# Vector-queue reordering from the output projection into the second feed-forward: residuals, weight splitting and the first gate/up scales

A Trainium2 kernel in raw Bass, reviewed for correctness before it was run.

## The reference

~~~python
import jax, jax.numpy as jnp
from jax import lax
import numpy as np
D_MODEL = 1024
BATCH = 1
SEQ = 512
DEPTH = 1
N_META = 16
ATT_HEADS = 8
ATT_KV_HEADS = 2
ATT_HEAD_DIM = 64
ATT_REP = ATT_HEADS // ATT_KV_HEADS
WINDOW = 128
BLOCK = 128
GLA_HEADS = 4
GLA_DK = 64
GLA_DV = 128
GLA_RANK = 16
GLA_TAU = 16.0
GLA_CHUNK = 64
N_DIR = 2
ATT_WIDTH = ATT_HEADS * ATT_HEAD_DIM
ATT_KV_WIDTH = ATT_KV_HEADS * ATT_HEAD_DIM
GLA_QK_WIDTH = GLA_HEADS * GLA_DK
GLA_WIDTH = GLA_HEADS * GLA_DV
MIX_WIDTH = ATT_WIDTH + GLA_WIDTH
PROJ_WIDTHS = (ATT_WIDTH, ATT_KV_WIDTH, ATT_KV_WIDTH, GLA_QK_WIDTH, GLA_QK_WIDTH, GLA_WIDTH, GLA_WIDTH, N_DIR * GLA_RANK)
IN_WIDTH = sum(PROJ_WIDTHS)
SPLIT_POINTS = tuple(int(v) for v in np.cumsum(PROJ_WIDTHS)[:-1])
D_FF = 2816
LN_EPS = 1e-5
DN_ALPHA = (2.0 * DEPTH) ** 0.25
DN_BETA = (8.0 * DEPTH) ** -0.25
kernel_name = "hymba_swa_gla_macaron_deepnorm_encoder"
def layer_norm(x, g, b):
    xf = x.astype(jnp.float32)
    mu = jnp.mean(xf, axis=-1, keepdims=True)
    xc = xf - mu
    var = jnp.mean(xc * xc, axis=-1, keepdims=True)
    return (xc * lax.rsqrt(var + LN_EPS) * g + b).astype(x.dtype)
def swiglu(h, w_gate, w_up, w_down):
    return (jax.nn.silu(h @ w_gate) * (h @ w_up)) @ w_down
def alibi_slopes():
    return np.array([2.0 ** (-8.0 * (i + 1) / ATT_HEADS) for i in range(ATT_HEADS)], np.float32)
def window_attention(q, k, v, sink):
    b, t = q.shape[:2]
    s = t - N_META
    nb = s // BLOCK
    G, R, Dh = ATT_KV_HEADS, ATT_REP, ATT_HEAD_DIM
    slopes = jnp.asarray(alibi_slopes()).reshape(G, R)
    sink = sink.reshape(G, R).astype(jnp.float32)
    q = q.reshape(b, t, G, R, Dh) * (Dh ** -0.5)
    qm, qr = q[:, :N_META], q[:, N_META:]
    km, kr = k[:, :N_META], k[:, N_META:]
    vm, vr = v[:, :N_META], v[:, N_META:]
    def band(z):
        zp = jnp.pad(z, ((0, 0), (BLOCK, BLOCK), (0, 0), (0, 0))).reshape(b, nb + 2, BLOCK, G, Dh)
        zb = jnp.concatenate([zp[:, :-2], zp[:, 1:-1], zp[:, 2:]], axis=2)
        return jnp.moveaxis(zb, 1, 0)
    qb = jnp.moveaxis(qr.reshape(b, nb, BLOCK, G, R, Dh), 1, 0)
    kb, vb = band(kr), band(vr)
    rel = jnp.arange(3 * BLOCK)[None, :] - BLOCK - jnp.arange(BLOCK)[:, None]
    in_win = jnp.abs(rel) <= WINDOW
    band_bias = -slopes[:, :, None, None] * jnp.abs(rel).astype(jnp.float32)
    key_idx = (jnp.arange(nb)[:, None] - 1) * BLOCK + jnp.arange(3 * BLOCK)[None, :]
    key_ok = (key_idx >= 0) & (key_idx < s)
    def block_fn(args):
        qn, kn, vn, okn = args
        s_band = jnp.einsum('bqgrd,bkgd->bgrqk', qn, kn) + band_bias
        s_band = jnp.where(in_win & okn[None, :], s_band, -jnp.inf)
        s_meta = jnp.einsum('bqgrd,bmgd->bgrqm', qn, km)
        s_sink = jnp.broadcast_to(sink[None, :, :, None, None], s_band.shape[:-1] + (1,))
        p = jax.nn.softmax(jnp.concatenate([s_band, s_meta, s_sink], axis=-1), axis=-1)
        return (jnp.einsum('bgrqk,bkgd->bqgrd', p[..., :3 * BLOCK], vn)
                + jnp.einsum('bgrqm,bmgd->bqgrd', p[..., 3 * BLOCK:3 * BLOCK + N_META], vm))
    o_real = lax.map(block_fn, (qb, kb, vb, key_ok))
    o_real = jnp.moveaxis(o_real, 0, 1).reshape(b, s, ATT_WIDTH)
    k_mq = jnp.concatenate([km, kr[:, :BLOCK]], axis=1)
    v_mq = jnp.concatenate([vm, vr[:, :BLOCK]], axis=1)
    qpos = jnp.arange(N_META)
    kpos = jnp.arange(N_META + BLOCK)
    rel_m = kpos[None, :] - qpos[:, None]
    is_meta_key = (kpos < N_META)[None, :]
    ok_m = is_meta_key | (jnp.abs(rel_m) <= WINDOW)
    bias_m = jnp.where(is_meta_key, 0.0, -slopes[:, :, None, None] * jnp.abs(rel_m).astype(jnp.float32))
    s_m = jnp.where(ok_m, jnp.einsum('bqgrd,bkgd->bgrqk', qm, k_mq) + bias_m, -jnp.inf)
    s_m_sink = jnp.broadcast_to(sink[None, :, :, None, None], s_m.shape[:-1] + (1,))
    p_m = jax.nn.softmax(jnp.concatenate([s_m, s_m_sink], axis=-1), axis=-1)
    o_meta = jnp.einsum('bgrqk,bkgd->bqgrd', p_m[..., :-1], v_mq).reshape(b, N_META, ATT_WIDTH)
    return jnp.concatenate([o_meta, o_real], axis=1)
def gla_direction(q, k, v, lg, inclusive):
    b, l = q.shape[:2]
    nc = l // GLA_CHUNK
    def chunks(z):
        return z.reshape(b, nc, GLA_CHUNK, GLA_HEADS, z.shape[-1]).transpose(1, 0, 3, 2, 4)
    qc, kc, vc, gc = chunks(q), chunks(k), chunks(v), chunks(lg)
    bc = jnp.cumsum(gc, axis=-2)
    ti = jnp.arange(GLA_CHUNK)
    mask = (ti[:, None] >= ti[None, :]) if inclusive else (ti[:, None] > ti[None, :])
    def step(state, xs):
        qn, kn, vn, bn = xs
        o_inter = jnp.einsum('bhtd,bhde->bhte', qn * jnp.exp(bn), state)
        decay = jnp.exp(jnp.where(mask[:, :, None], bn[:, :, :, None, :] - bn[:, :, None, :, :], -jnp.inf))
        a = jnp.einsum('bhtd,bhsd,bhtsd->bhts', qn, kn, decay)
        o = o_inter + jnp.einsum('bhts,bhse->bhte', a, vn)
        b_last = bn[:, :, -1:, :]
        state = (state * jnp.exp(b_last[:, :, 0, :])[..., None]
                 + jnp.einsum('bhsd,bhse->bhde', kn * jnp.exp(b_last - bn), vn))
        return state, o
    state0 = jnp.zeros((b, GLA_HEADS, GLA_DK, GLA_DV), jnp.float32)
    _, o = lax.scan(step, state0, (qc, kc, vc, bc))
    return o.transpose(1, 0, 3, 2, 4).reshape(b, l, GLA_HEADS, GLA_DV)
def gla_mixer(q, k, v, g, z, w2, bias, norm_g):
    b, t = q.shape[:2]
    z = z.reshape(b, t, N_DIR, GLA_RANK)
    lg = jax.nn.log_sigmoid(jnp.einsum('btnr,nrk->btnk', z, w2) + bias) / GLA_TAU
    lead = GLA_CHUNK - N_META
    pad = ((0, 0), (lead, 0), (0, 0), (0, 0))
    def prep(a, d):
        return jnp.pad(a.reshape(b, t, GLA_HEADS, d), pad)
    qh = prep(q * (GLA_DK ** -0.5), GLA_DK)
    kh = prep(k, GLA_DK)
    vh = prep(v, GLA_DV)
    lf = prep(lg[:, :, 0], GLA_DK)
    lb = prep(lg[:, :, 1], GLA_DK)
    o_f = gla_direction(qh, kh, vh, lf, True)
    o_b = jnp.flip(gla_direction(jnp.flip(qh, 1), jnp.flip(kh, 1), jnp.flip(vh, 1), jnp.flip(lb, 1), False), 1)
    o = (o_f + o_b)[:, lead:]
    o = o * lax.rsqrt(jnp.mean(o * o, axis=-1, keepdims=True) + LN_EPS) * norm_g
    return o.reshape(b, t, GLA_WIDTH) * jax.nn.silu(g)
def token_mixer(h, w_in, attn_sink, gla_w2, gla_b, gla_norm_g, w_out):
    b, t = h.shape[:2]
    proj = (h @ w_in).astype(jnp.float32)
    aq, ak, av, gq, gk, gv, gg, gz = jnp.split(proj, SPLIT_POINTS, axis=-1)
    o_att = window_attention(aq.reshape(b, t, ATT_HEADS, ATT_HEAD_DIM),
                             ak.reshape(b, t, ATT_KV_HEADS, ATT_HEAD_DIM),
                             av.reshape(b, t, ATT_KV_HEADS, ATT_HEAD_DIM), attn_sink)
    o_gla = gla_mixer(gq, gk, gv, gg, gz, gla_w2, gla_b, gla_norm_g)
    return jnp.concatenate([o_att, o_gla], axis=-1).astype(h.dtype) @ w_out
def setup_inputs(seed: int = 0) -> dict:
    key = jax.random.key(seed)
    ks = jax.random.split(key, 24)
    nrm = jax.random.normal
    f32 = jnp.float32
    def gain(k, shape):
        return 1.0 + 0.02 * nrm(k, shape, f32)
    def small(k, shape, s=0.02):
        return s * nrm(k, shape, f32)
    return {
        'x': nrm(ks[0], (BATCH, SEQ, D_MODEL), f32),
        'meta_tokens': nrm(ks[1], (N_META, D_MODEL), f32),
        'ln_in_g': gain(ks[2], (D_MODEL,)),
        'ln_in_b': small(ks[3], (D_MODEL,)),
        'ffn1_ln_g': gain(ks[4], (DEPTH, D_MODEL)),
        'ffn1_ln_b': small(ks[5], (DEPTH, D_MODEL)),
        'ffn1_w_gate': nrm(ks[6], (DEPTH, D_MODEL, D_FF), f32) * D_MODEL ** -0.5,
        'ffn1_w_up': nrm(ks[7], (DEPTH, D_MODEL, D_FF), f32) * D_MODEL ** -0.5,
        'ffn1_w_down': nrm(ks[8], (DEPTH, D_FF, D_MODEL), f32) * (D_FF ** -0.5 * DN_BETA),
        'w_in': nrm(ks[9], (DEPTH, D_MODEL, IN_WIDTH), f32) * D_MODEL ** -0.5,
        'attn_sink': small(ks[10], (DEPTH, ATT_HEADS), 0.5),
        'gla_gate_w2': nrm(ks[11], (DEPTH, N_DIR, GLA_RANK, GLA_QK_WIDTH), f32) * GLA_RANK ** -0.5,
        'gla_gate_b': small(ks[12], (DEPTH, N_DIR, GLA_QK_WIDTH), 0.1),
        'gla_norm_g': gain(ks[13], (DEPTH, GLA_DV)),
        'w_out': nrm(ks[14], (DEPTH, MIX_WIDTH, D_MODEL), f32) * (MIX_WIDTH ** -0.5 * DN_BETA),
        'mix_ln_g': gain(ks[15], (DEPTH, D_MODEL)),
        'mix_ln_b': small(ks[16], (DEPTH, D_MODEL)),
        'ffn2_w_gate': nrm(ks[17], (DEPTH, D_MODEL, D_FF), f32) * D_MODEL ** -0.5,
        'ffn2_w_up': nrm(ks[18], (DEPTH, D_MODEL, D_FF), f32) * D_MODEL ** -0.5,
        'ffn2_w_down': nrm(ks[19], (DEPTH, D_FF, D_MODEL), f32) * (D_FF ** -0.5 * DN_BETA),
        'ffn2_ln_g': gain(ks[20], (DEPTH, D_MODEL)),
        'ffn2_ln_b': small(ks[21], (DEPTH, D_MODEL)),
    }
def reference(x, meta_tokens, ln_in_g, ln_in_b, ffn1_ln_g, ffn1_ln_b, ffn1_w_gate, ffn1_w_up, ffn1_w_down,
              w_in, attn_sink, gla_gate_w2, gla_gate_b, gla_norm_g, w_out, mix_ln_g, mix_ln_b,
              ffn2_w_gate, ffn2_w_up, ffn2_w_down, ffn2_ln_g, ffn2_ln_b):
    b = x.shape[0]
    meta = jnp.broadcast_to(meta_tokens[None].astype(x.dtype), (b, N_META, D_MODEL))
    h = layer_norm(jnp.concatenate([meta, x], axis=1), ln_in_g, ln_in_b)
    for i in range(DEPTH):
        h = layer_norm(DN_ALPHA * h + 0.5 * swiglu(h, ffn1_w_gate[i], ffn1_w_up[i], ffn1_w_down[i]),
                       ffn1_ln_g[i], ffn1_ln_b[i])
        h = layer_norm(DN_ALPHA * h + token_mixer(h, w_in[i], attn_sink[i], gla_gate_w2[i], gla_gate_b[i],
                                                  gla_norm_g[i], w_out[i]),
                       mix_ln_g[i], mix_ln_b[i])
        h = layer_norm(DN_ALPHA * h + 0.5 * swiglu(h, ffn2_w_gate[i], ffn2_w_up[i], ffn2_w_down[i]),
                       ffn2_ln_g[i], ffn2_ln_b[i])
    return h[:, N_META:]
_drawn_inputs = setup_inputs
def setup_inputs(seed=0):
    import zlib
    import numpy as np
    out = dict(_drawn_inputs(seed))
    spreads = {}
    factors = {'attn_sink': 25.626,
     'gla_gate_b': 6.229,
     'gla_norm_g': 23.912,
     'mix_ln_g': 2.828,
     'mix_ln_b': 2.817,
     'ffn2_ln_g': 8.71,
     'ffn2_ln_b': 8.111}
    for name, (base, spread) in spreads.items():
        noise = np.random.default_rng([zlib.crc32(name.encode()), seed]).standard_normal(out[name].shape)
        drawn = base * np.exp(spread * noise) if base else spread * noise
        out[name] = __import__('jax').numpy.asarray(drawn.astype(out[name].dtype))
    for name, factor in factors.items():
        out[name] = (out[name] * factor).astype(out[name].dtype)
    return out
~~~

## The kernel before

This version passed the check below.

Parts that the change does not touch are left out, as marked.

~~~python
import itertools
from contextlib import ExitStack
import numpy as np
import concourse.bass as bass
from concourse import mybir
F32 = mybir.dt.float32
F16 = mybir.dt.float16
I32 = mybir.dt.int32
ALU = mybir.AluOpType
ACT = mybir.ActivationFunctionType
AX = mybir.AxisListType
LARGEST = bass.bass_isa.ReduceOp.max
P = 128
D_MODEL, SEQ, N_META = 1024, 512, 16
T = SEQ + N_META
HALF = T // 2
KD = D_MODEL // P
D_FF = 2816
KF = D_FF // P
HEADS, GROUPS, DH = 8, 2, 64
REP = HEADS // GROUPS
WINDOW = BLOCK = 128
NB = SEQ // BLOCK
G_HEADS, DK, DV, RANK, TAU = 4, 64, 128, 16, 16.0
N_DIR = 2
PAIRS = G_HEADS * DK // P
CH = 88
NCH = T // CH
MID = CH // 2
EPS = 1e-5
ALPHA = 2.0 ** 0.25
NEG = -1e30
EXP_LIMIT = 40.0 * TAU
SINK_COL = N_META
KEYS = T + 1
S_MID = N_META + 1 + 3 * BLOCK
S_END = N_META + 1 + 2 * BLOCK
C_G = [0, 16, 32, 48]
C_B = [8, 24, 40, 56]
C_NORM = 64
C_GATE = 65
C_SINK = 69
N_PAR = C_SINK + HEADS
N_GU, N_DN = KF, KD
IN_COLS = [N_DIR * RANK + 2 * P] + [2 * P] * 8
N_IN, N_OUT = len(IN_COLS), KD // 2
GU = [0, N_GU + N_DN + N_IN + N_OUT]
DN = [GU[0] + N_GU, GU[1] + N_GU]
IN0 = DN[0] + N_DN
OUT0 = IN0 + N_IN
GU_COLS = 2 * KD * P
DN_COLS = KF * P
OUT_COLS = KD * 2 * P
SLOT = DN_COLS
N_CONST = 5
N_TOK = SEQ // P
PRODUCTS = ((0, 0), (1, 0), (0, 1))
EXP_MASK = 0x7F800000
EXP_ONE = float(1 << 23)
EXP_TOP = 14
XF_GU, XF_IN, XF_INQ, XF_FOUND = [0, 2], 1, 3, 4
KF_A = KF - 6
N_FULL = 5
DN_ORDER = [0, 1, 2, 5, 3, 4, 6, 7]
DN_AT = [DN_ORDER.index(q) for q in range(N_DN)]
FULL = {1: N_FULL, 2: 2, 3: N_FULL}
N_RES = 2 * N_DN - N_FULL
RES = {1: 0, 2: N_RES, 3: N_RES + 2 * KD - FULL[2]}
LN_DONE = {1: 0, 2: 2 * KD, 3: 4 * KD}
X_DONE = {0: 0, 1: KD, 2: 3 * KD}
HID, HID_B, MIX = [0, 3], [1, 4], 2
N_FOUND = 5
N_XF = XF_FOUND + N_FOUND
N_SUM = KD - 2
SQ_DONE = {1: 0, 2: KD + 1, 3: 2 * (KD + 1)}
SUMS = {1: 0, 2: KD, 3: KD + N_SUM + KD - 1 - FULL[2]}
NORM_SUMS = [0, 2]
NORM_STEPS = 6
B_STEPS = 9
def slopes():
    return [2.0 ** (-8.0 * (i + 1) / HEADS) for i in range(HEADS)]
def build(nc, x_in, meta_in, params, rel_in, head_in, ident_in, masks_in, reset_in, w2_in,
          gate, up, down, w_in, w_out, out):
    with ExitStack() as ctx:
        def sb(name, shape, dt=F32):
            return ctx.enter_context(nc.sbuf_tensor(name, shape, dt))
        def sem(name):
            return ctx.enter_context(nc.semaphore(name))
        PS = ctx.enter_context(nc.psum_tensor("PS", [P, 8, 512], F32))
        H = sb("H", [P, KD, T])
        X = sb("X", [P, KD, T])
# ... lines 92 to 168 left out
        V = part("X", [P, PAIRS, N_DIR, T])
# ... lines 170 to 184 left out
        PT = [part(pool, [P, GROUPS, 4, REP * BLOCK]) for pool in ("X", "big")]
# ... lines 186 to 194 left out
        N_UNIT = NB * REP
# ... lines 196 to 205 left out
        SUM, MEAN, VAR, ROOT = range(4)
        META = N_TOK
# ... lines 208 to 250 left out
        w_max = sem("w_max")
        w_all = sem("w_all")
        w_scale = sem("w_scale")
        w_hi = sem("w_hi")
# ... lines 255 to 343 left out
        Z = N_DIR * RANK
        TILES = ([("z", 0, 0, 0)] + [("gk", i, 0, Z + P * i) for i in range(PAIRS)] + [("gq", i, 1, P * i) for i in range(PAIRS)]
                 + [("gv", i, 2 + i // NCH, 0) for i in range(2 * NCH)] + [("g", i, 4 + i // 2, P * (i % 2)) for i in range(G_HEADS)]
                 + [("aq", i, 6 + i // 2, P * (i % 2)) for i in range(REP)] + [("ak", 0, 8, 0), ("av", 0, 8, P)])
        GK, GQ, GV, GG, AQ, AK, AV = 1, 3, 5, 5 + 2 * NCH, 9 + 2 * NCH, 13 + 2 * NCH, 14 + 2 * NCH
        EARLY = [0, 4, 2, 6]
        LAST_OF = [max(n for n, t in enumerate(TILES) if t[2] == c) for c in range(N_IN)]
        GATES = [(j, d) for j in range(PAIRS) for d in range(N_DIR)]
        UNITS = [(n, j) for n in range(NB) for j in range(REP)]
# ... lines 353 to 391 left out
        def _(sp):
# ... lines 393 to 404 left out
            for f in range(2):
                for m in range(2):
                    if f:
                        sp.wait_ge(w_ready, GU[f] + m - 1)
                        load_gu(f, m, (GU[f] + m) % 2)
                with sp.Fori(0, (N_GU - 2) // 2) as i:
                    for t in range(2):
                        sp.wait_ge(w_ready, GU[f] + 1 + t + 2 * i)
                        load_gu(f, 2 * i + 2 + t, (GU[f] + t) % 2)
                for n, q in enumerate(DN_ORDER):
                    sp.wait_ge(w_ready, DN[f] + n - 1)
# ... lines 416 to 429 left out
        def _(pe):
# ... lines 431 to 524 left out
            def gu_half(m, h, between):
                pe.wait_ge(w_ready, GU[1] + m + 1)
                pe.wait_ge(hid_done, KF + m + 1)
                for n, (a, b) in enumerate(itertools.product(range(KD if m == 0 else 2), range(2 if m == 0 else KD))):
# ... lines 529 to 531 left out
                    for wp, xp in PRODUCTS:
                        if m == 0 and g == 0 and wp == 0:
                            pe.wait_ge((x_hi, x_ready)[xp], ln_tile(2, KD * h + k) + 1)
                        mm = nc.tensor.matmul(acc_half(1, 4 * m + 2 * g, h), wsp[:, (GU[1] + m) % 2, wp, (g * KD + k) * P:(g * KD + k + 1) * P],
                                              xs[:, xp, k, token_half(2, h)],
                                              start=k == 0 and wp + xp == 0, stop=k == KD - 1 and xp == 1)
                if h:
                    mm.then_inc(gu_ready, 1)
            def ffn(f):
                if f == 0:
                    for m in range(2):
                        gu_tile(GU[f] + m, (GU[f] + m) % 2, m, m, f, first=m == 0)
                else:
                    gu_half(0, 0, (4, lambda: mean(2, 1)))
# ... lines 546 to 548 left out
                with pe.Fori(0, (N_GU - 2) // 2) as i:
                    for t in range(2):
                        gu_tile(GU[f] + 2 + t + 2 * i, (GU[f] + t) % 2, 2 * i + 2 + t, t, f)
                pe.wait_ge(hid_done, 2 + KF * (f + 1) - 1)
                L = 2 * f + 1
# ... lines 554 to 911 left out
        def _(act):
# ... lines 913 to 935 left out
            def start_tokens():
# ... lines 937 to 956 left out
                for k in range(KD):
                    if k == 5:
                        split_hi(GU[0] + 1, 1, GU_COLS)
                    x = PS[:, 4 + k % 4, 0:SEQ]
                    act.wait_ge(tok_turned, k + 1)
# ... lines 962 to 993 left out
            def ffn(f):
                for m in range(2):
                    c = GU[f] + m
                    if m:
                        split_hi(c + 1, (c + 1) % 2, GU_COLS)
                    silu_tile(c, c % 2, m, m, f)
                with act.Fori(0, (KF_A - 2) // 2) as i:
                    for t in range(2):
                        c, slot = GU[f] + 2 + t + 2 * i, (GU[f] + t) % 2
                        split_hi(c + 1, 1 - slot, GU_COLS)
                        silu_tile(c, slot, 2 * i + 2 + t, t, f)
# ... lines 1005 to 1014 left out
                def chunk_hi(m):
                    c = GU[f] + m
                    split_hi(c, c % 2, GU_COLS if m < KF else DN_COLS)
                def silu(m):
                    c = GU[f] + m
                    silu_tile(c, c % 2, m, m % 2, f)
                chunk_hi(17)
# ... lines 1022 to 1268 left out
            act.wait_ge(res_ready, RES[2] + 2)
            split_hi(GU[1], GU[1] % 2, GU_COLS)
            layer_norm_squares(2, 0)
            act.wait_ge(res_ready, RES[2] + 4 + KD - FULL[2])
            split_hi(GU[1] + 1, (GU[1] + 1) % 2, GU_COLS)
            layer_norm_rest(2, 0)
            layer_norm_squares(2, 1)
# ... lines 1276 to 1278 left out
        def _(dve):
# ... lines 1280 to 1295 left out
            def fold_squares(L):
# ... lines 1297 to 1300 left out
                for i, n in enumerate((2, 1)):
                    a, b = squares[:, 0:n, 0:w], squares[:, n:2 * n, 0:w]
                    dve.wait_ge(sq_folded, at + i + 1)
                    nc.vector.tensor_tensor(a, a, b, ALU.add).then_inc(sq_folded, 1)
            def half_rstd(L, h):
                t = token_half(L, h)
                dve.wait_ge(std_ready, 2 * (L - 1) + h + 1)
                nc.vector.reciprocal(rstd[:, t], std[:, t]).then_inc(rstd_ready, 1)
            def half_norm(L, h, first, last):
                t = token_half(L, h)
                def lo(k):
# ... lines 1312 to 1342 left out
            def split(c, slot, cols, xf=None, used=None):
                chunk_scale(c, slot, xf, used)
                chunk_lo(c, slot, cols)
            def chunk_scale(c, slot, xf=None, used=None):
                one = slice(slot, slot + 1)
                dve.wait_ge(w_all, c + 1)
                scale_of(call[:, one], cexp[:, one], cneg[:, one], wscale[:, one], winv[:, one], w_scale, 4 * c)
                if used is not None:
                    dve.wait_ge(proj_done, used)
                if xf is not None:
                    out_scale_of(c, slot, xf)
            def chunk_lo(c, slot, cols):
                one = slice(slot, slot + 1)
                dve.wait_ge(w_hi, c + 1)
                nc.vector.scalar_tensor_tensor(wsp[:, slot, 1, 0:cols], stage[:, slot, 0:cols], wscale[:, one],
                                               wsp[:, slot, 0, 0:cols], ALU.mult, ALU.subtract).then_inc(w_ready, 1)
            def out_scale_of(c, slot, xf):
                dve.wait_ge(w_scale, 4 * c + 4)
                nc.vector.tensor_tensor(oscale[:, slot:slot + 1], winv[:, slot:slot + 1], xinv[:, xf:xf + 1],
# ... lines 1362 to 1365 left out
                                               tokens(f, tmp_a[:, s, :]), ALU.mult, ALU.mult).then_inc(hid_done, 1)
            def down_residual(f, q, h=None):
                L = 2 * f + 1
                i = q if h != 1 else q + N_DN - N_FULL
                s = i % 2
                dve.wait_ge(out_scale, DN[f] + DN_AT[q] + 1)
                dve.wait_ge(out_scale_b, N_DN * f + DN_AT[q] + 1)
                def part(ap):
                    return tokens(f, ap) if h is None else ap[:, token_half(L, h)]
                def sums(bank):
                    return acc(f, bank) if h is None else PS[:, bank, 0:ln_width(L)]
                bank = 2 * s if h is None else 1 + s
                dve.wait_ge(res_ready, RES[L] + i + 1)
                nc.vector.scalar_tensor_tensor(part(X[:, q, :]), sums(bank), dscale[:, q:q + 1], part(H[:, q, :]),
                                               ALU.mult, ALU.add).then_inc(res_a, 1)
                dve.wait_ge(res_a, N_RES * f + i + 1)
                dve.wait_ge(res_ready_b, N_RES * f + i + 1)
                nc.vector.scalar_tensor_tensor(part(X[:, q, :]), sums(4 + bank), dscale_b[:, q:q + 1], part(X[:, q, :]),
                                               ALU.mult, ALU.add).then_inc(res_done, 1)
                if h is None and q:
                    add_tile(L, q)
                elif h is not None and q < KD - 1:
                    add_half(L, q, h)
            def out_residual(n, h=None):
                i = n if h != 1 else n + KD - FULL[2]
                dve.wait_ge(res_ready, RES[2] + i + 1)
                src = acc(1, 2 * (n % 2)) if h is None else PS[:, 4 * h + 2 * (n % 2), 0:SEQ // 2]
                t = slice(N_META, T) if h is None else token_half(2, h)
                nc.vector.scalar_tensor_tensor(X[:, n, t], src, dscale[:, n // 2:n // 2 + 1], H[:, n, t],
                                               ALU.mult, ALU.add).then_inc(res_done, 1)
                if h is None and n:
                    add_tile(2, n)
                elif h is not None and n < KD - 1:
                    add_half(2, n, h)
            def out_max(i):
                c = OUT0 + i
                chunk_max(c, c % 2, c // 2, OUT_COLS if i < N_OUT else GU_COLS)
            def out_scale_found(i):
                c = OUT0 + i
                dve.wait_ge(w_scale, 4 * c + 4)
                nc.vector.tensor_tensor(dscale[:, i:i + 1], winv[:, c % 2:c % 2 + 1],
                                        xinv[:, XF_FOUND + MIX:XF_FOUND + MIX + 1], ALU.mult).then_inc(out_scale, 1)
            def out_weight_scale(i):
                c = OUT0 + i
                chunk_scale(c, c % 2, XF_GU[1] if i >= N_OUT else None)
                if i < N_OUT:
                    out_scale_found(i)
            def out_weight_lo(i):
                c = OUT0 + i
                if i >= N_OUT:
                    chunk_lo(c, c % 2, GU_COLS)
                    return
                dve.wait_ge(w_hi, c + 1)
                nc.vector.scalar_tensor_tensor(w_out_view(i, 1), stage[:, c % 2, 0:OUT_COLS].rearrange("p (k n) -> p k n", k=KD),
                                               wscale[:, c % 2:c % 2 + 1], w_out_view(i, 0), ALU.mult, ALU.subtract).then_inc(w_ready, 1)
            def back_scale(i, share):
                one = slice(i, i + 1)
                dve.wait_ge(h_all, i + 1)
                scale_of(hall[:, one], hexp[:, one], hneg[:, one], hscale[:, one], hinv[:, one], h_step, 4 * i)
                dve.wait_ge(h_step, 4 * i + 4)
                nc.vector.tensor_scalar(xinv[:, XF_FOUND + i:XF_FOUND + i + 1], hinv[:, one], share, None, ALU.mult).then_inc(xf_done, 1)
            def ffn(f):
                def step(m):
                    c = GU[f] + m
                    last = m == KF - 1
                    cols = DN_COLS if last else GU_COLS
                    if m:
                        chunk_max(c + 1, (c + 1) % 2, (c + 1) // 2, cols, m - 1, f)
                        split(c + 1, (c + 1) % 2, cols, None if last else XF_GU[f])
                    else:
                        chunk_lo(c + 1, (c + 1) % 2, cols)
                    hidden_tile(m, c % 2, m % 2, f)
                def largest_hidden(i, first, last, reductions):
                    dve.wait_ge(h_max, (KF + 2) * f + last + reductions)
                    nc.vector.tensor_reduce(hm[:, i:i + 1], hmax[:, first:last], AX.X, ALU.max).then_inc(h_max, 1)
                def written_max(m):
                    dve.wait_ge(hid_done, 2 + KF * f + m + 1)
                    hidden_max(f, m)
                def hidden_lo(first, last):
                    for m in range(first, last):
                        i = HID[f] if m < KF_A else HID_B[f]
                        dve.wait_ge(hs_hi, KF * f + m + 1)
                        t = ln_cols(2 * f)
                        nc.vector.scalar_tensor_tensor(hid_s[:, m, 1, t], hid[:, m + 2, t], hscale[:, i:i + 1], hid_s[:, m, 0, t],
                                                       ALU.mult, ALU.subtract).then_inc(hs_ready, 1)
                if f == 0:
                    step(0)
                    step(1)
                else:
                    c = GU[f] + 2
                    dve.wait_ge(w_all, c + 1)
                    hidden_tile(0, c % 2, 0, f)
                    chunk_scale(c, c % 2, XF_GU[f])
                    written_max(0)
                    chunk_lo(c, c % 2, GU_COLS)
                    hidden_tile(1, (c + 1) % 2, 1, f)
                with dve.Fori(0, (KF_A - 2) // 2) as i:
                    for t in range(2):
                        m, c, slot = 2 + t + 2 * i, GU[f] + 2 + t + 2 * i, (GU[f] + t) % 2
                        chunk_max(c + 1, 1 - slot, (GU[f] + t + 3) // 2 + i, GU_COLS, m - 1, f)
                        split(c + 1, 1 - slot, GU_COLS, XF_GU[f])
                        hidden_tile(m, slot, t, f)
                def next_chunk_max(m):
                    c = GU[f] + m
                    if m < KF:
                        chunk_max(c, c % 2, c // 2, GU_COLS, m - 2, f)
                    else:
                        chunk_max(c, c % 2, c // 2, DN_COLS)
                def next_chunk_scale(m):
                    c = GU[f] + m
                    chunk_scale(c, c % 2, XF_GU[f] if m < KF else None)
                def next_chunk_lo(m):
                    c = GU[f] + m
                    chunk_lo(c, c % 2, GU_COLS if m < KF else DN_COLS)
                def hidden(m):
                    hidden_tile(m, (GU[f] + m) % 2, m % 2, f)
                next_chunk_max(17)
                largest_hidden(HID[f], 0, KF_A, 0)
                next_chunk_scale(17)
                back_scale(HID[f], 0.5 / ALPHA)
                next_chunk_lo(17)
                hidden(16)
                for m in range(18, KF):
                    lo = 3 * (m - 18)
                    next_chunk_max(m)
                    hidden_lo(lo, lo + 1)
                    next_chunk_scale(m)
                    hidden_lo(lo + 1, lo + 3)
                    next_chunk_lo(m)
                    if m + 1 == KF:
                        next_chunk_max(KF)
                    hidden(m - 1)
                written_max(KF - 2)
                next_chunk_scale(KF)
                hidden_lo(12, 14)
                next_chunk_lo(KF)
                hidden_lo(14, 15)
                next_chunk_max(KF + 1)
                hidden(KF - 1)
                written_max(KF - 1)
                largest_hidden(HID_B[f], KF_A, KF, 1)
                next_chunk_scale(KF + 1)
                hidden_lo(15, KF_A)
                back_scale(HID_B[f], 0.5 / ALPHA)
                next_chunk_lo(KF + 1)
                hidden_lo(KF_A, KF)
                dve.wait_ge(xf_done, HID_B[f] + 1)
                def down_scales(n):
                    c, q = DN[f] + n, DN_ORDER[n]
                    dve.wait_ge(w_scale, 4 * c + 4)
                    nc.vector.tensor_tensor(dscale[:, q:q + 1], winv[:, c % 2:c % 2 + 1],
                                            xinv[:, XF_FOUND + HID[f]:XF_FOUND + HID[f] + 1], ALU.mult).then_inc(out_scale, 1)
                    nc.vector.tensor_tensor(dscale_b[:, q:q + 1], winv[:, c % 2:c % 2 + 1],
                                            xinv[:, XF_FOUND + HID_B[f]:XF_FOUND + HID_B[f] + 1], ALU.mult).then_inc(out_scale_b, 1)
                def next_max(n):
                    c = DN[f] + n
                    if n < N_DN:
                        chunk_max(c, c % 2, c // 2, DN_COLS)
                    elif f == 0:
                        chunk_max(c, c % 2, c // 2, KD * IN_COLS[n - N_DN])
                def next_scale(n):
                    c = DN[f] + n
                    if n < N_DN:
                        chunk_scale(c, c % 2)
                        down_scales(n)
                    elif f == 0:
                        chunk_scale(c, c % 2, (XF_IN, XF_INQ)[n - N_DN])
                def next_lo(n):
                    c = DN[f] + n
                    if n < N_DN:
                        q = DN_ORDER[n]
                        dve.wait_ge(w_hi, c + 1)
                        nc.vector.scalar_tensor_tensor(w_down(f, q, 1), stage[:, c % 2, 0:DN_COLS], wscale[:, c % 2:c % 2 + 1],
                                                       w_down(f, q, 0), ALU.mult, ALU.subtract).then_inc(w_ready, 1)
                    elif f == 0:
                        chunk_lo(c, c % 2, KD * IN_COLS[n - N_DN])
                for n in range(2):
                    down_scales(n)
                next_max(2)
                next_scale(2)
                next_max(3)
                next_lo(2)
                next_scale(3)
# ... lines 1549 to 1575 left out
                L = 2 * f + 1
                centre(L, 0)
                fold_squares(L)
                down_residual(f, 5, 1)
                half_rstd(L, 0)
                half_norm(L, 0, 0, 4)
                down_residual(f, 6, 1)
                half_norm(L, 0, 4, KD)
                down_residual(f, 7, 1)
                centre(L, 1)
                half_rstd(L, 1)
                half_norm(L, 1, 0, KD)
            def gate_floor(q):
                d = GATES[q][1]
# ... lines 1590 to 1668 left out
            def projection_scale(i):
                c = IN0 + i
                if i == N_IN:
                    chunk_scale(c, c % 2)
                    return
                chunk_scale(c, c % 2, XF_INQ if i in (1, 6, 7) else XF_IN, 2 + LAST_OF[i - 2] + 1)
                for n, t in enumerate(TILES):
                    if t[0] == "aq" and t[2] == i:
# ... lines 1677 to 1861 left out
                nc.vector.reciprocal(tok(ROOT, i), tok(ROOT, i)).then_inc(tok_rstd, 1)
                dve.wait_ge(tok_rstd, i + 1)
                nc.vector.tensor_scalar(x_tok[:, i, :], x_tok[:, i, :], tok(MEAN, i), tok(ROOT, i),
                                        ALU.add, ALU.mult).then_inc(tok_normed, 1)
            def meta_norm():
                dve.wait_ge(meta_std, 1)
                nc.vector.reciprocal(tok(ROOT, META), tok(ROOT, META)).then_inc(meta_rstd, 1)
                dve.wait_ge(meta_rstd, 1)
                nc.vector.tensor_scalar(meta_x, meta_x, tok(MEAN, META), tok(ROOT, META), ALU.add, ALU.mult).then_inc(meta_normed, 1)
            def meta_affine():
                shape = [P, KD, N_META]
                h = H[:, :, 0:N_META]
                dve.wait_ge(meta_turned, 1)
                nc.vector.tensor_tensor(h, PS[:, 3, 0:P].rearrange("p (t k) -> p k t", k=KD),
                                        par[:, C_G[0]:C_G[0] + KD].unsqueeze(2).to_broadcast(shape), ALU.mult).then_inc(meta_gain, 1)
                dve.wait_ge(meta_gain, 1)
                nc.vector.tensor_tensor(h, h, par[:, C_B[0]:C_B[0] + KD].unsqueeze(2).to_broadcast(shape), ALU.add).then_inc(meta_h, 1)
            def tok_affine(k):
                if k % 2:
                    dve.wait_ge(x_hi, k + 1)
                    nc.vector.tensor_scalar(H[:, k, N_META:T], PS[:, 4 + k % 4, 0:SEQ], par[:, C_G[0] + k:C_G[0] + k + 1],
                                            par[:, C_B[0] + k:C_B[0] + k + 1], ALU.mult, ALU.add).then_inc(h_in_v, 1)
            def tok_lo(k):
                dve.wait_ge(x_hi, k + 1)
                dve.wait_ge(h_in_v if k % 2 else h_in, k // 2 + 1)
                nc.vector.scalar_tensor_tensor(xs[:, 1, k, N_META:T], H[:, k, N_META:T], xscale[:, 0:1], xs[:, 0, k, N_META:T],
                                               ALU.mult, ALU.subtract).then_inc(x_ready, 1)
            layer_norm_scales()
            dve.wait_ge(meta_loaded, 16)
            nc.vector.tensor_reduce(tok(SUM, META), meta_x, AX.X, ALU.add).then_inc(meta_sum, 1)
            tok_total(0)
            tok_minus_mean(0, tok_sum, 1)
            dve.wait_ge(meta_avg, 1)
            nc.vector.tensor_scalar(tok(MEAN, META), PS[:, 3, P:P + 1], -1.0, None, ALU.mult).then_inc(meta_mean, 1)
            tok_total(1)
            tok_minus_mean(1, tok_sum, 2)
            tok_norm(0)
            meta_norm()
            tok_norm(1)
            chunk_max(0, 0, 0, GU_COLS)
            tok_minus_mean(2, tok_sum_2, 1)
            tok_total(3)
            tok_minus_mean(3, tok_sum, 3)
            chunk_scale(0, 0, XF_GU[0])
            meta_affine()
            tok_norm(2)
            chunk_lo(0, 0, GU_COLS)
            tok_norm(3)
            dve.wait_ge(meta_hi, 1)
            nc.vector.scalar_tensor_tensor(xs[:, 1, :, 0:N_META], H[:, :, 0:N_META], xscale[:, 0:1], xs[:, 0, :, 0:N_META],
                                           ALU.mult, ALU.subtract).then_inc(meta_lo, 1)
            for k in range(KD):
                tok_affine(k)
                tok_lo(k)
                if k == 1:
                    chunk_max(1, 1, 0, GU_COLS)
                if k == 3:
                    chunk_scale(1, 1, XF_GU[0])
            ffn(0)
            mixer_projections()
            dve.wait_ge(o_done, PAIRS * NCH)
            nc.vector.tensor_copy(rel_1[:, :], rel[:, :]).then_inc(rel_copied, 1)
            att_max(0)
            att_max(1)
            att_norm(0)
            for u in range(len(UNITS)):
                if u + 1 < len(UNITS):
                    att_norm(u + 1)
                if u + 3 == len(UNITS):
                    out_max(1)
                if u + 2 < len(UNITS):
                    att_max(u + 2)
                if u + 3 == len(UNITS):
                    out_weight_scale(1)
                n, j = UNITS[u]
                if u == 1:
                    back_scale(MIX, 1.0 / ALPHA)
                    dve.wait_ge(xf_done, MIX + 1)
                    out_scale_found(0)
                if u < NORM_STEPS:
                    norm_step(3 * NORM_STEPS + u)
                if n and j == 2:
                    att_out_lo(n - 1)
                if n == NB - 1:
                    gla_out_lo(j)
            out_max(2)
            out_weight_lo(1)
            att_out_lo(NB - 1)
            out_weight_scale(2)
            out_max(3)
            out_weight_lo(2)
            out_weight_scale(3)
            out_residual(0)
            out_weight_lo(3)
            out_residual(1)
            out_residual(2, 0)
            out_residual(3, 0)
            out_max(4)
            out_weight_scale(4)
            out_residual(4, 0)
            out_weight_lo(4)
            out_residual(5, 0)
            out_max(5)
            out_residual(6, 0)
            out_weight_scale(5)
            out_residual(7, 0)
            centre(2, 0)
            out_residual(2, 1)
            fold_squares(2)
            out_residual(3, 1)
            out_weight_lo(5)
            out_residual(4, 1)
            half_rstd(2, 0)
            out_residual(5, 1)
            half_norm(2, 0, 0, 4)
            out_residual(6, 1)
            half_norm(2, 0, 4, KD)
            out_residual(7, 1)
            centre(2, 1)
            chunk_max(GU[1] + 2, GU[1] % 2, GU[1] // 2 + 1, GU_COLS)
            half_rstd(2, 1)
            half_norm(2, 1, 0, KD)
            ffn(1)
        @block.gpsimd
        def _(pool):
            nc.gpsimd.memset(ones[:, :], 1.0 / D_MODEL).then_inc(ready0, 1)
            nc.gpsimd.memset(ones_dv[:, :], 1.0 / DV).then_inc(ready0, 1)
            nc.gpsimd.memset(eps[:, 0:1], EPS).then_inc(ready0, 1)
            nc.gpsimd.memset(eps[:, 1:2], EPS / ALPHA ** 2).then_inc(ready0, 1)
            nc.gpsimd.memset(kT[:, SINK_COL:SINK_COL + 1], 0.0).then_inc(ready0, 1)
            nc.gpsimd.memset(mmax[:, G_HEADS + 1:G_HEADS + 2], 0.0).then_inc(ready0, 1)
            for n, s in enumerate((hid_done, hid_done, res_done, res_done, proj_done, proj_done)):
                nc.gpsimd.memset(credit[:, n:n + 1], 0.0).then_inc(s, 1)
            def over_all(c):
                pool.wait_ge(w_max, c + 1)
                nc.gpsimd.partition_all_reduce(call[:, c % 2:c % 2 + 1], cmax[:, c % 2:c % 2 + 1], P, LARGEST).then_inc(w_all, 1)
            def over_all_h(i, after):
                pool.wait_ge(h_max if i != MIX else m_max, after)
                nc.gpsimd.partition_all_reduce(hall[:, i:i + 1], hm[:, i:i + 1], P, LARGEST).then_inc(h_all, 1)
            pool.wait_ge(ready0, 6)
            nc.gpsimd.partition_all_reduce(warm[:, 0:1], ones[:, 0:1], P, LARGEST).then_inc(warmed, 1)
            pool.wait_ge(b_max, 1)
            nc.gpsimd.partition_all_reduce(ball[:, :], bmax[:, :], P, LARGEST).then_inc(b_all, 1)
            for f in range(2):
                for c in range(0 if f == 0 else OUT0 + 1, DN[f] + 2):
                    over_all(c)
                    if c == GU[f] + KF_A + 1:
                        over_all_h(HID[f], (KF + 2) * f + KF_A + 1)
                over_all_h(HID_B[f], (KF + 2) * (f + 1))
                for c in range(DN[f] + 2, OUT0 + 1 if f == 0 else DN[f] + N_DN):
                    over_all(c)
                if f == 0:
                    over_all_h(MIX, 1)
def shape_constants():
    i, m = np.arange(BLOCK)[:, None], np.arange(3 * BLOCK)[None, :]
    dist = np.abs(m - BLOCK - i).astype(np.float32)
    band = np.where(dist <= WINDOW, -dist, NEG).astype(np.float32)
    zeros = np.zeros((BLOCK, N_META + 1), np.float32)
    rel = np.concatenate([zeros, band, zeros, band[:, BLOCK:]], 1)
    half = np.arange(P)[:, None] // DH
    head = np.zeros((P, REP + HEADS), np.float32)
    head[:, :REP] = 1 / np.array(slopes(), np.float32)[half * REP + np.arange(REP)[None, :]]
    head[:, REP:] = 1 / np.array(slopes(), np.float32)
    s, t = np.arange(CH)[:, None], np.arange(CH)[None, :]
    masks = np.stack([s <= t, s > t], 1).astype(np.float32)
    reset = np.ones((P, T), np.float32)
    reset[:, ::CH] = 0.0
    return {"rel": rel, "head": head,
            "ident": np.eye(P, dtype=np.float32), "masks": masks, "reset": reset}
def lay_out(x, meta_tokens, ln_in_g, ln_in_b, ffn1_ln_g, ffn1_ln_b, ffn1_w_gate, ffn1_w_up, ffn1_w_down,
            w_in, attn_sink, gla_gate_w2, gla_gate_b, gla_norm_g, w_out, mix_ln_g, mix_ln_b,
            ffn2_w_gate, ffn2_w_up, ffn2_w_down, ffn2_ln_g, ffn2_ln_b):
    def kcols(w):
        return w.reshape(-1, P, w.shape[1]).transpose(1, 0, 2)
    def chunks(w, cols):
        k = kcols(w)
        n = w.shape[1] // cols
        return k.reshape(P, -1, n, cols).transpose(2, 0, 1, 3).reshape(n, P, -1)
    segment = np.arange(P) // KD
    block_mean = (segment[:, None] == segment[None, :]).astype(np.float32) / D_MODEL
    arrays = {"x": x[0].reshape(N_TOK, P, D_MODEL), "meta": np.concatenate([meta_tokens.reshape(P, P), block_mean], 1)}
    cols = [v.reshape(KD, P).T for v in (ln_in_g, ln_in_b, ffn1_ln_g, ffn1_ln_b, mix_ln_g, mix_ln_b, ffn2_ln_g, ffn2_ln_b)]
    cols.append(gla_norm_g.reshape(DV, 1))
    cols.append(gla_gate_b.reshape(N_DIR * PAIRS, P).T)
    cols.append(np.broadcast_to(attn_sink.reshape(1, HEADS), (P, HEADS)))
    arrays["params"] = np.concatenate(cols, 1)
    w2 = np.zeros((N_DIR * RANK, N_DIR, PAIRS * P), gla_gate_w2.dtype)
    for d in range(N_DIR):
        w2[d * RANK:(d + 1) * RANK, d] = gla_gate_w2[0, d]
    arrays["w2"] = w2
    for f, (g, u, dn) in enumerate([(ffn1_w_gate, ffn1_w_up, ffn1_w_down), (ffn2_w_gate, ffn2_w_up, ffn2_w_down)]):
        arrays[f"gate{f}"] = chunks(g[0], P)
        arrays[f"up{f}"] = chunks(u[0], P)
        arrays[f"down{f}"] = chunks(dn[0], P)
    at = np.cumsum([0, HEADS * DH, GROUPS * DH, GROUPS * DH, G_HEADS * DK, G_HEADS * DK, G_HEADS * DV, G_HEADS * DV,
                    N_DIR * RANK])
    aq, ak, av, gq, gk, gv, gg, gz = [w_in[0][:, a:b] for a, b in zip(at[:-1], at[1:])]
    aq = aq.reshape(D_MODEL, GROUPS, REP, DH).transpose(0, 2, 1, 3).reshape(D_MODEL, -1)
    groups = [[gz, gk], [gq], [gv[:, :256]], [gv[:, 256:]], [gg[:, :256]], [gg[:, 256:]], [aq[:, :256]], [aq[:, 256:]],
              [ak, av]]
    for n, ws in enumerate(groups):
        arrays[f"w_in{n}"] = kcols(np.concatenate(ws, 1)).reshape(P, -1)
    wo = w_out[0]
    att = wo[:HEADS * DH].reshape(GROUPS, REP, DH, D_MODEL).transpose(1, 0, 2, 3).reshape(-1, D_MODEL)
    arrays["w_out"] = chunks(np.concatenate([att, wo[HEADS * DH:]], 0), 2 * P)
    return arrays
def kernel(**inputs):
    import concourse.bacc as bacc
    from concourse.bass_utils import run_bass_kernel_spmd
    arrays = lay_out(**{k: np.asarray(v) for k, v in inputs.items()})
    arrays.update(shape_constants())
    arrays = {k: np.ascontiguousarray(v) for k, v in arrays.items()}
    nc = bacc.Bacc("TRN2", target_bir_lowering=False, num_devices=1)
    ap = {k: nc.dram_tensor(f"in_{k}", v.shape, F32, kind="ExternalInput").ap() for k, v in arrays.items()}
    out = nc.dram_tensor("out_T", (KD, P, SEQ), F32, kind="ExternalOutput").ap()
# ... lines 2077 to 2083 left out
~~~

## The change

The output projection's residual tiles are evacuated from PSUM sooner, with the weight maximum, scale and low-half steps placed between them so that the vector engine does not sit behind slower producers. The power-of-two scale of the third gate/up chunk of the second feed-forward is found before the last layer-norm half. Only its combined output scale stays behind the first hidden tile, because that tile still uses the slot's old value. Arithmetic and the other engines' programs are unchanged.

~~~diff
--- before.py
+++ after.py
@@ -1452,11 +1452,10 @@
                     step(0)
                     step(1)
                 else:
                     c = GU[f] + 2
-                    dve.wait_ge(w_all, c + 1)
                     hidden_tile(0, c % 2, 0, f)
-                    chunk_scale(c, c % 2, XF_GU[f])
+                    out_scale_of(c, c % 2, XF_GU[f])
                     written_max(0)
                     chunk_lo(c, c % 2, GU_COLS)
                     hidden_tile(1, (c + 1) % 2, 1, f)
                 with dve.Fori(0, (KF_A - 2) // 2) as i:
@@ -1948,38 +1947,39 @@
             out_weight_lo(1)
             att_out_lo(NB - 1)
             out_weight_scale(2)
             out_max(3)
+            out_residual(0)
             out_weight_lo(2)
+            out_residual(1)
             out_weight_scale(3)
-            out_residual(0)
+            out_residual(2, 0)
             out_weight_lo(3)
-            out_residual(1)
-            out_residual(2, 0)
             out_residual(3, 0)
             out_max(4)
+            out_residual(4, 0)
             out_weight_scale(4)
-            out_residual(4, 0)
-            out_weight_lo(4)
             out_residual(5, 0)
             out_max(5)
             out_residual(6, 0)
-            out_weight_scale(5)
             out_residual(7, 0)
             centre(2, 0)
             out_residual(2, 1)
+            out_residual(3, 1)
+            out_weight_scale(5)
             fold_squares(2)
-            out_residual(3, 1)
+            out_residual(4, 1)
+            out_weight_lo(4)
+            out_residual(5, 1)
+            half_rstd(2, 0)
+            out_residual(6, 1)
+            half_norm(2, 0, 0, 4)
+            out_residual(7, 1)
+            half_norm(2, 0, 4, KD)
             out_weight_lo(5)
-            out_residual(4, 1)
-            half_rstd(2, 0)
-            out_residual(5, 1)
-            half_norm(2, 0, 0, 4)
-            out_residual(6, 1)
-            half_norm(2, 0, 4, KD)
-            out_residual(7, 1)
             centre(2, 1)
             chunk_max(GU[1] + 2, GU[1] % 2, GU[1] // 2 + 1, GU_COLS)
+            chunk_scale(GU[1] + 2, GU[1] % 2)
             half_rstd(2, 1)
             half_norm(2, 1, 0, KD)
             ffn(1)
         @block.gpsimd
~~~

## The check

The check is the build for the chip, then a run in the instruction-level simulator with its race detector on. The run must end, and the outputs must be finite and agree with the reference within bounds. The ways it can end:

A. it passes
B. a data race: two accesses to the same memory (SBUF, PSUM or DRAM) that nothing orders, a PSUM bank conflict among them
C. a semaphore race: a wait that different increments can meet, or an increment or clear that is not ordered with a wait and can change what the wait sees
D. deadlock or hang: instructions wait on each other for ever, whether the build finds the cycle, the simulator stops, or the run times out
E. NaN or inf turns up in an output or on the way
F. wrong values: finite, but they differ from the reference by more than the check allows
G. a read of memory that was never written or still holds another tile's data, or an access out of bounds
H. the build refuses the kernel: no space, an operand or instruction that the hardware rules do not allow, or a check of the builder such as low-precision accumulation
I. the chip stops the program with an error

## The review, before the run

The numbers used are `OUT0` = 39 and `GU[1]` = 43. So `out_*(0..3)` are chunks 39–42, `out_*(4)` is 43 (slot 1), `out_*(5)` is 44 (slot 0), and `GU[1] + 2` is 45 (slot 1).

**Semaphore order.** Maxima still run 41, 42, 43, 44, 45, scales 41 to 45 and low halves 40 to 44. `w_max`, `w_scale` (base `4 * c`) and `w_ready` therefore keep their meaning. Residuals keep the order 0, 1, (2..7, 0), (2..7, 1), so `res_done` and the sums count as before. Chunk 45 increments `out_scale` only once, because `chunk_scale(GU[1] + 2, GU[1] % 2)` passes no `xf` and `out_scale_of` runs later.

**Stage reuse and loads.**
- Load 43 waits for `w_ready` 42, from `out_weight_lo(2)`, which is before `out_max(4)`.
- Load 44 waits for 43, from `out_weight_lo(3)`, which is before `out_max(5)`.
- Load 45 waits for 44, from `out_weight_lo(4)`, which is before the chunk-45 maximum.

No cycle is seen here.

**Projection tiles.** Tiles 4 and 5 need `w_ready` 42 and tiles 6 and 7 need 43. Both low halves precede the matching residual waits. `dscale[:, n // 2]` has no direct wait in `out_residual`. For columns 1–3, `out_scale_found(i)` still precedes `out_weight_lo(i)`, whose `w_ready` gates the PE tile behind `res_ready`. Column 0 is written at `u == 1`, before `att_out_lo(NB - 1)`.

**ACT against DVE.**
- `split_hi(43)` needs scale 43 and `res_ready` at `RES[2]+2`.
- `split_hi(44)` needs `RES[2]+10`, which is tile (3,1), and scale 44. The scale now follows `out_residual(3, 1)`, which waits for the same tile.
- `fold_squares(2)` needs squares that ACT issues before that wait.
- `layer_norm_rest(2, 0)` follows `split_hi(44)`, so `half_rstd(2, 0)` can complete.

**PE order.** The fold now follows residual (3,1). This deadlocks only if PE waits for the folded squares before finishing tile (3,1). That part of PE is not shown. ACT takes the root only after tile (3,1) and another split, so an earlier variance matmul would bring nothing. With two `res_done` credits, (6,1) needs residual (4,1) and (7,1) needs (5,1), and both can be reached.

**Early scale of chunk 45.** It overwrites `wscale` and `winv` of slot 1.
- `wscale` for 43 was last read by `split_hi(43)` and `out_weight_lo(4)`; the latter waited on `w_hi` 44.
- `winv` for 43 was read in `out_weight_scale(4)`.
- `chunk_scale` itself waits for `w_all` 46, so the removed wait before `hidden_tile(0, ...)` is redundant.
- Pool reaches chunk 45 with no hidden-maximum reduction in the way.

**Earlier ACT split of 45.** It can now overlap `hidden_tile(0)`. It follows ACT's own tile-0 SiLU, hence PE's completed tile 0, so the `wsp` slot is free. Tile 1 uses the other `tmp_a` slot. The next split still waits for scale 46, behind both hidden tiles.

**Least trusted place.** `hidden_tile(0, c % 2, 0, f)` should read `oscale[:, 1]`, and `out_scale_of` overwrites it next. The `w_scale` wait of 184 was met earlier, so no semaphore now separates that read from the write. Before, four scale steps lay between them. This is a write after a read on one in-order engine. The VectorE skill page documents the stale case as read after write, so this direction should hold unless the detector is stricter. ACT's read is ordered by the hidden tile's dependence on SiLU.

**PSUM and aliasing.** Gate/up writes to banks 4 and 6 come after `mean(2, 1)`, which needs residual (7,1). Layer-norm half 0 writes other token columns than the half-1 residuals read. Moving residuals 0 and 1 earlier writes `X` only after PE has consumed the attention probabilities in `PT[0]`.

**Numerics and shapes.** Operands, dtypes and formulas are unchanged. `out_scale_of` is in scope with three arguments.

Chances: A 76%, B 8%, C 2%, D 8%, E 1%, F 3%, G 1%, H 1%, I 0%.

Forecast: A.

## The result

The version failed with a data race.

~~~text
RaceCondition: Single-core race (core 0)
WRITE(oscale) without proper synchronization with prior op READ(oscale) which is DVE instruction #916, but this WRITE is only synchronized with DVE instructions through #915.
Prior Instruction I-7543 : DVE TensorScalarPtr wait:S[silu_ready]>=23 out=[dt.float32@big_set+1072:[[12672, 128], [1, 512]]] in=[dt.float32@PS_set+1024:[[4096, 128], [1, 512]], dt.float32@oscale_set+1:[[2, 128], [1, 1]], dt.float32@tmp_a_set+16:[[1056, 128], [1, 512]]] op0=AluOpType.mult reverse0=False op1=AluOpType.mult reverse1=False apply_transpose=False is_tensor_scalar_addr=False is_scalar_tensor_tensor=True is_tensor_tensor_scan=False negate_second_output=False  update:S[hid_done]++1
Current Instruction I-7545 : DVE TensorTensor wait:S[w_scale]>=184 out=[dt.float32@oscale_set+1:[[2, 128], [1, 1]]] in=[dt.float32@winv_set+1:[[2, 128], [1, 1]], dt.float32@xinv_set+2:[[9, 128], [1, 1]]] op=AluOpType.mult  update:S[out_scale]++1
~~~

## The repair

A later version passed the same check. Against the failing version:

~~~diff
--- before.py
+++ after.py
@@ -1448,20 +1448,20 @@
                         t = ln_cols(2 * f)
                         nc.vector.scalar_tensor_tensor(hid_s[:, m, 1, t], hid[:, m + 2, t], hscale[:, i:i + 1], hid_s[:, m, 0, t],
                                                        ALU.mult, ALU.subtract).then_inc(hs_ready, 1)
                 if f == 0:
                     step(0)
                     step(1)
                 else:
                     c = GU[f] + 2
                     hidden_tile(0, c % 2, 0, f)
+                    written_max(0)
                     out_scale_of(c, c % 2, XF_GU[f])
-                    written_max(0)
                     chunk_lo(c, c % 2, GU_COLS)
                     hidden_tile(1, (c + 1) % 2, 1, f)
                 with dve.Fori(0, (KF_A - 2) // 2) as i:
                     for t in range(2):
                         m, c, slot = 2 + t + 2 * i, GU[f] + 2 + t + 2 * i, (GU[f] + t) % 2
                         chunk_max(c + 1, 1 - slot, (GU[f] + t + 3) // 2 + i, GU_COLS, m - 1, f)
                         split(c + 1, 1 - slot, GU_COLS, XF_GU[f])
                         hidden_tile(m, slot, t, f)
                 def next_chunk_max(m):
~~~

## Why

The two accesses are neighbours in the second feed-forward's opening. `hidden_tile(0, c % 2, 0, f)` reads `oscale`, and the next line, `out_scale_of(c, c % 2, XF_GU[f])`, overwrites it.

With `GU[1]` = 22 + 8 + 9 + 4 = 43, `c` is 45 and `c % 2` is 1. Chunks 43 and 45 share slot 1, so both accesses name `oscale[:, 1]`. The message agrees. The read, I-7543, has `oscale_set+1` as an input, waits `S[silu_ready]>=23` (22 tiles of the first feed-forward plus one) and increments `hid_done`. The write, I-7545, has `oscale_set+1` as output and `xinv_set+2` as input, which is `XF_GU[1]`.

The write has one wait, `dve.wait_ge(w_scale, 4 * c + 4)`, with 4 * 45 + 4 = 184. In the passing version the whole `chunk_scale(c, c % 2, XF_GU[f])` stood behind `hidden_tile(0, ...)`. The instructions that raised `w_scale` to 184 were therefore later in the vector queue than the read. Since that version passed, the detector evidently took a wait on a later vector instruction as covering the earlier ones.

The change moved those instructions to `chunk_scale(GU[1] + 2, GU[1] % 2)`, before `half_rstd(2, 1)`, and left only `out_scale_of` behind the tile. The same 184 is now reached by instructions ahead of the read, so the wait says nothing about it. The detector finds the write ordered after vector instructions through #915, while the read is #916. Program order on one engine does not count as synchronization here.

The repair moves `written_max(0)` between the two. Its first line is `dve.wait_ge(hid_done, 2 + KF * f + m + 1)`, which is 2 + 22 + 0 + 1 = 25. Two of those increments are the pool's credits, 22 come from the first feed-forward, and the 25th is the increment of I-7543 itself. The vector queue cannot reach the write until the read has completed. This is a true ordering, not a way round the detector. It costs no new wait, because the wait already stood one line too late. What `hidden_max` does after it in `written_max` is not shown and is beside the point.

The other parts of the change needed no repair under this check, although moving `chunk_scale` earlier is what emptied the wait. The dropped `dve.wait_ge(w_all, c + 1)`, the early `chunk_scale` and the whole residual reordering remain in the version that passed.

The evidence does not say which instruction #915 is, nor what I-7544 is. It also does not say whether the run reached anything past this point before stopping.

## On a chip

Not settled. The VectorE skill page measures stale data on the Vector engine for a read after a write with no semaphore between, and it shows nothing for a write that follows a read of the same `[P, 1]` scalar; so harm on a chip rests on nothing shown, and the established objection is the checker's.

## The review in hindsight

The review named the exact pair and its arithmetic: "The `w_scale` wait of 184 was met earlier, so no semaphore now separates that read from the write." It then let the place go with "so this direction should hold unless the detector is stricter", gave B 8% and chose A.

The assumption not checked was that queue order on one engine satisfies the race detector for a write after a read. The question was the check's standard, and the review answered it with what a skill page had measured on the chip.

The code gave a warning. Where `projection_scale` passes `used`, `chunk_scale` places `dve.wait_ge(proj_done, used)` in front of `out_scale_of`, so there an `oscale` column is rewritten after the last tile of the chunk two before is counted done. In the visible loop, `split` puts the scale steps behind the previous reader before rewriting the column. The changed line was the one visible rewrite with neither guard, and `written_max(0)`, whose wait supplies it, stood directly below. Having found no semaphore, the review should have forecast B.

## What to carry to other kernels

When a computation is split so that part of it moves earlier, look at what its semaphore wait covered by accident: here a wait on vector instructions queued behind a reader had also covered that reader for the detector, and it stopped doing so once those instructions moved ahead of it. For every overwrite of a small per-slot scalar, look for a wait that cannot be met before the last reader's own increment. In this run the race detector did not accept program order on the Vector engine for a write after a read. On the Vector engine, a write after a read between which a review finds no covering wait or explicit drain should be counted as a race under such a check, whatever the hardware may tolerate.
